# A change to a kernel

A Trainium2 kernel in raw Bass. Each change is traced through the code before it is run; then its result is given, and at the end why.

## The inputs

From the reference program:

~~~python
D_MODEL = 1024
BATCH = 1
SEQ = 1024
DEPTH = 2
DEC_BATCH = 8
DEC_SEQ = 4
PAST_LEN = 256
PAGE_SIZE = 128
HEAD_DIM = 64
RET_HEADS = 6
RET_WIDTH = RET_HEADS * HEAD_DIM
SB_HEADS = 6
SB_WIDTH = SB_HEADS * HEAD_DIM
CONV_WIDTH = 256
CONV_K = 31
MIX_WIDTH = RET_WIDTH + SB_WIDTH + CONV_WIDTH
IN_WIDTH = 4 * RET_WIDTH + 4 * SB_WIDTH + 3 * CONV_WIDTH
RET_CHUNK = 128
SB_BLOCK = 128
SB_BIAS_INIT = -5.0
ROPE_BASE = 10000.0
EPS = 1e-6
kernel_name = 'hybrid_retention_stickbreak_conformer_step'
_drawn_inputs = setup_inputs
def setup_inputs(seed: int = 0) -> dict:
    key = jax.random.key(seed)
    ks = jax.random.split(key, 20)
    n_pages = PAST_LEN // PAGE_SIZE
    n_used = DEC_BATCH * n_pages
    n_pool = n_used + n_used // 4
    f32 = jnp.float32
    nrm = lambda k, s: jax.random.normal(k, s, f32)
    page_table = jax.random.permutation(ks[0], n_pool)[:n_used].reshape(DEC_BATCH, n_pages).astype(jnp.int32)
    return {
        'x_prompt': nrm(ks[1], (BATCH, SEQ, D_MODEL)),
        'x_sample': nrm(ks[2], (DEC_BATCH, DEC_SEQ, D_MODEL)),
        'state_ret': nrm(ks[3], (DEPTH, DEC_BATCH, RET_HEADS, HEAD_DIM, HEAD_DIM)),
        'cache_k': nrm(ks[4], (DEPTH, n_pool, PAGE_SIZE, SB_HEADS, HEAD_DIM)),
        'cache_v': nrm(ks[5], (DEPTH, n_pool, PAGE_SIZE, SB_HEADS, HEAD_DIM)),
        'state_conv': 0.5 * nrm(ks[6], (DEPTH, DEC_BATCH, CONV_K - 1, CONV_WIDTH)),
        'page_table': page_table,
        'norm_pre': 1.0 + 0.05 * nrm(ks[7], (DEPTH, D_MODEL)),
        'w_in': nrm(ks[8], (DEPTH, D_MODEL, IN_WIDTH)) * D_MODEL ** -0.5,
        'ret_gn_w': 1.0 + 0.05 * nrm(ks[9], (DEPTH, RET_WIDTH)),
        'sb_bias': SB_BIAS_INIT + 0.1 * nrm(ks[17], (DEPTH, SB_HEADS)),
        'conv_dw_w': nrm(ks[10], (DEPTH, CONV_K, CONV_WIDTH)) * CONV_K ** -0.5,
        'conv_dw_b': 0.01 * nrm(ks[11], (DEPTH, CONV_WIDTH)),
        'conv_ln_w': 1.0 + 0.05 * nrm(ks[12], (DEPTH, CONV_WIDTH)),
        'conv_ln_b': 0.01 * nrm(ks[13], (DEPTH, CONV_WIDTH)),
        'conv_pw_w': nrm(ks[14], (DEPTH, CONV_WIDTH, CONV_WIDTH)) * CONV_WIDTH ** -0.5,
        'w_out': nrm(ks[15], (DEPTH, MIX_WIDTH, D_MODEL)) * MIX_WIDTH ** -0.5,
        'norm_post': 1.0 + 0.05 * nrm(ks[16], (DEPTH, D_MODEL)),
    }
def setup_inputs(seed=0):
    import zlib
    import numpy as np
    out = dict(_drawn_inputs(seed))
    spreads = {}
    factors = {'sb_bias': 8.0, 'conv_dw_b': 5.37, 'conv_ln_b': 8.0}
    for name, (base, spread) in spreads.items():
        noise = np.random.default_rng([zlib.crc32(name.encode()), seed]).standard_normal(out[name].shape)
        drawn = base * np.exp(spread * noise) if base else spread * noise
        out[name] = __import__('jax').numpy.asarray(drawn.astype(out[name].dtype))
    for name, factor in factors.items():
        out[name] = (out[name] * factor).astype(out[name].dtype)
    return out
~~~

## The kernel

This version passes the check below. Parts that the changes do not touch are left out, as marked.

~~~python
from contextlib import ExitStack
import numpy as np
import concourse.bass as bass
from concourse import mybir
F32 = mybir.dt.float32
F32R = mybir.dt.float32r
BF16 = mybir.dt.bfloat16
I32 = mybir.dt.int32
ALU = mybir.AluOpType
ACT = mybir.ActivationFunctionType
D_MODEL, SEQ, DEPTH = 1024, 1024, 2
DEC_BATCH, DEC_SEQ, PAST_LEN, PAGE = 8, 4, 256, 128
HEAD_DIM, HEADS, CONV_W, CONV_K = 64, 6, 256, 31
N_PAGES = PAST_LEN // PAGE
N_POOL = DEC_BATCH * N_PAGES * 5 // 4
ROPE_BASE, EPS = 10000.0, 1e-6
P = 128
KB = D_MODEL // P
NS = DEC_BATCH * DEC_SEQ
NT = SEQ + NS
CH = 3
CW = NT // CH
QB = SEQ // P
LAST = NT - P
PAIRS = HEADS // 2
CB = CONV_W // P
HIST = CONV_K - 1
FIRST_COLUMN = {"rq": 0, "rk": 3, "rv": 6, "rg": 9, "sq": 12, "sk": 15, "sv": 18, "sg": 21, "ca": 24, "cb": 26, "cg": 28}
MIX_SLOT = {"r": 0, "s": PAIRS, "c": 2 * PAIRS}
GLU_SLOT = [2, 5]
UNITS = []
for kb in range(QB):
    width = SEQ - kb * P
    parts = -(-width // 512)
    for i in range(parts):
        UNITS.append((kb, kb * P + i * (width // parts), width // parts))
NEVER = -(2.0 ** 100)
E_MAX = 2.0 ** 62
EXP_LN = "natural_log_exp_and_others"
C_ID, C_TRI, C_ONE, C_BLK, C_CH, C_ROT, C_CAUSAL, C_CAUSAL9, C_BATCH9, C_EPS = 0, 128, 256, 384, 512, 640, 768, 896, 928, 936
C_NEG = 937
C_ALL = C_NEG + P
D_Q, D_K, D_Q9, D_BOTH9, D_K9, D_STEP, D_STEP9 = 0, 256, 384, 448, 480, 608, 609
D_ALL = 610
V_PRE, V_POST, V_GN, V_BIAS, V_DW, V_DWB, V_LNW, V_LNB, V_PW = 0, 8, 16, 19, 25, 87, 89, 91, 93
V_ALL = 93 + CB * CONV_W
def shape_constants():
# ... lines 48 to 50 left out
    c[:, C_ID:C_ID + P] = np.eye(P)
    c[:, C_TRI:C_TRI + P] = -(i[:, None] >= i[None, :]).astype(f)
    c[:, C_ONE:C_ONE + P] = 1.0
    c[:, C_BLK:C_BLK + P] = (i[:, None] // HEAD_DIM == i[None, :] // HEAD_DIM) / HEAD_DIM
    c[:, C_CH:C_CH + P] = 1.0 / CONV_W
    half = HEAD_DIM // 2
    for m in range(P):
        if m % HEAD_DIM < half:
            c[m + half, C_ROT + m] = -1.0
        else:
            c[m - half, C_ROT + m] = 1.0
    c[:, C_CAUSAL:C_CAUSAL + P] = i[:, None] <= i[None, :]
    row = i - (P - NS)
    col = np.arange(NS)
    own = (row[:, None] >= 0) & (row[:, None] // DEC_SEQ == col[None, :] // DEC_SEQ)
    c[:, C_CAUSAL9:C_CAUSAL9 + NS] = own & (row[:, None] <= col[None, :])
    c[:, C_BATCH9:C_BATCH9 + DEC_BATCH] = (row[:, None] >= 0) & (row[:, None] // DEC_SEQ == np.arange(DEC_BATCH)[None, :])
# ... lines 68 to 71 left out
    ok = own & (row[:, None] < col[None, :])
    ok = np.repeat(ok.reshape(P, DEC_BATCH, 1, DEC_SEQ), 2, axis=2).reshape(P, 2 * NS)
    masks[:, P:] = np.where(ok, 0.0, NEVER)
    inv = np.power(f(ROPE_BASE), (-2.0 * np.arange(half, dtype=f) / HEAD_DIM).astype(f)).astype(f)
    pos = np.concatenate([np.arange(SEQ), PAST_LEN + np.arange(NS) % DEC_SEQ]).astype(f)
    angle = (inv[i % half][:, None] * pos[None, :]).astype(f).astype(np.float64)
    turn = np.stack([np.cos(angle), np.sin(angle)], 1).astype(f)
    d = np.zeros((PAIRS, P, D_ALL), f)
    for p in range(PAIRS):
        lg = np.log(1.0 - 2.0 ** (-5.0 - (2 * p + i // HEAD_DIM)))[:, None]
        t = np.arange(P)[None, :]
        q = np.exp((t + 1) * lg)
        q9 = np.exp((col[None, :] % DEC_SEQ + 1) * lg)
# ... lines 85 to 95 left out
    def __init__(self, sem, counts, complete):
        self.sem, self.counts, self.complete, self.n = sem, counts, complete, 0
    def mark(self, event, by=1):
        self.n += by
        self.counts[event] = self.n
        return by
    def alias(self, event):
        self.counts[event] = self.n
    def at(self, event):
        return self.counts[event] if self.complete else 1
def named_schedule():
    def project(name, j):
        return [("proj", (name, j), c) for c in range(CH)]
    def turned(name, p):
        a = project(name, p)
        return [a[0], a[1], ("rot", name, p, 0), a[2], ("rot", name, p, 1), ("rot", name, p, 2)]
    def values(name, p):
        return project(name, p) + [("vtok", name, p, j) for j in range(CH)]
    def retention_blocks(p):
        return turned("rq", p) + turned("rk", p) + values("rv", p)
    def stick_blocks(p):
        return project("sq", p) + project("sk", p) + values("sv", p)
    def retention(p):
        main = [[("att", p, n)] * (n <= QB) + [("ro", p, n - 1)] * (n > 0) for n in range(QB + 2)]
        return main + [[("ds9", p, 0)], [("ds9", p, 1)]]
    def group_norm(p):
        return [("gn_mean", p, 0), ("gn_mean", p, 1), ("gn_var", p, 0), ("gn_mean", p, 2), ("gn_var", p, 1), ("gn_var", p, 2)]
    def cost(step):
        return {"proj": 8, "taps": 2, "glu_rest": 2, "att": 3, "ro": 2, "ds9": 3, "gn_mean": 2, "gn_var": 2}.get(step[0], 2)
    def between(main, filler, weights=None):
        weights = weights or [1] * len(main)
        whole, out, done, spent, passed = sum(map(cost, filler)), [], 0, 0, 0
        for group, weight in zip(main, weights):
            out += group
            passed += weight
            while done < len(filler) and (spent + cost(filler[done]) / 2) * sum(weights) <= whole * passed:
                spent += cost(filler[done])
                out.append(filler[done])
                done += 1
        return out + filler[done:]
    def singly(steps):
        return [[x] for x in steps]
# ... lines 138 to 162 left out
        for u, (_, _, width) in enumerate(UNITS):
# ... lines 164 to 171 left out
    for c, step in enumerate(project("sg", PAIRS - 1)):
# ... lines 173 to 179 left out
BLOCKS = list(dict.fromkeys(step[1] for step in named_schedule() if step[0] == "proj"))
PROJ = BLOCKS[:-KB]
def schedule():
    return [("proj", BLOCKS.index(step[1]), step[2]) if step[0] == "proj" else step for step in named_schedule()]
def build(nc, io, counts):
    complete = bool(counts)
    STEPS = schedule()
    ctx = ExitStack()
    with ctx:
        def sb(name, shape, dt=F32):
            return ctx.enter_context(nc.sbuf_tensor(name, shape, dt))
        def bank(name):
            return ctx.enter_context(nc.psum_tensor(name, [P, 512], F32))
        sems = []
        def sig(name):
            sems.append(ctx.enter_context(nc.semaphore(name)))
            return Signal(sems[-1], counts.setdefault(name, {}), complete)
        H_hi = sb("H_hi", [P, KB, NT], F32R)
        H_lo = sb("H_lo", [P, KB, NT], F32R)
        MX = sb("MX", [P, KB, NT])
# ... lines 200 to 205 left out
        turn = sb("turn_sb", [P, 2, NT])
        decay = sb("decay_sb", [P, D_ALL])
        vec = sb("vec_sb", [P, V_ALL])
        pages = sb("pages", [1, DEC_BATCH * N_PAGES], I32)
        ret_q = sb("ret_q", [P, NT])
        sb_k = sb("sb_k", [P, NT])
        sb_q = sb("sb_q", [P, 2, NT])
        raw_rot = sb("raw_rot", [P, 2, CW])
        rot_a = sb("rot_a", [P, 2, CW])
        wide = sb("wide", [P, 4, CW])
        squares = wide[:, 2:4, :]
        gate = sb("gate", [P, NT])
        rstd = sb("rstd", [P, 1, CW])
        sumsq = sb_k[:].rearrange("p (c n) -> p c n", c=CH)
        state = sb("state", [P, P])
# ... lines 221 to 224 left out
        att = sb("att", [P, 2, 2, P])
# ... lines 226 to 232 left out
        def part(n, m):
            cuts.append(cuts[-1] + n * m)
            return attend[:, cuts[-2]:cuts[-1]].rearrange("p (n m) -> p n m", n=n)
# ... lines 236 to 245 left out
        ring = [bank("ring0"), bank("ring1")]
        Z = [bank(f"Z{i}") for i in range(4)]
        TOT, AV = bank("TOT"), bank("AV")
        SUM_X, SUM_Y = [z[:, 0:CW] for z in Z[:3]], [z[:, 0:CW] for z in (Z[3], TOT, AV)]
        def cc(a, n=P):
            return const[:, a:a + n]
        ident, negtri, ones, blk, ch_mean, rotm = (cc(a) for a in (C_ID, C_TRI, C_ONE, C_BLK, C_CH, C_ROT))
        causal, causal9, batch9, eps, negones = cc(C_CAUSAL), cc(C_CAUSAL9, NS), cc(C_BATCH9, DEC_BATCH), cc(C_EPS, 1), cc(C_NEG)
        def vv(a, n=1):
            return vec[:, a:a + n]
        pw = vec[:, V_PW:V_PW + CB * CONV_W].rearrange("p (k n) -> p k n", k=CB)
        def cs(c):
            return slice(c * CW, (c + 1) * CW)
# ... lines 259 to 262 left out
        U, B = len(UNITS), len(BLOCKS)
        z9 = Z[0][:, 0:6 * NS]
        def of_head(a, h):
            return a.rearrange("p (g h t) -> p g h t", h=2, t=DEC_SEQ)[:, :, h, :]
# ... lines 267 to 280 left out
        s_full = sig("s_full")
# ... lines 282 to 287 left out
        s_lo = {"dve": sig("s_lo_dve"), "pool": sig("s_lo_pool")}
        s_scaled = sig("s_scaled")
        s_new = {"dve": sig("s_new_dve"), "pool": sig("s_new_pool")}
        s_copy = sig("s_copy")
        s_sqo = sig("s_sqo")
        s_q = sig("s_q")
        s_rota = sig("s_rota")
        s_rotb = sig("s_rotb")
        s_rope = sig("s_rope")
        s_sig = sig("s_sig")
        s_glu = sig("s_glu")
        s_tap = sig("s_tap")
        s_mid = sig("s_mid")
# ... lines 301 to 323 left out
        LO_BY = {"norm": ["pool" if k in (0, 2, 3, 5, 6) else "dve" for k in range(KB)],
                 "split": ["pool" if k in (0, 3, 6) else "dve" for k in range(KB)]}
        NEW_BY = ["dve" if k in (2, 4, 7) else "pool" for k in range(KB)]
        def wait_lo(engine, src, c):
            for name, sg in s_lo.items():
                engine.wait_ge(sg.sem, sg.at((src, c, max(k for k in range(KB) if LO_BY[src][k] == name))))
        def wait_lo_of(engine, src, c, k):
            sg = s_lo[LO_BY[src][k]]
            engine.wait_ge(sg.sem, sg.at((src, c, k)))
        def wait_new(engine, c, k):
            sg = s_new[NEW_BY[k]]
            engine.wait_ge(sg.sem, sg.at((c, k)))
        s_pages, s_masks, s_turn = (ctx.enter_context(nc.semaphore(name)) for name in ("s_pages", "s_masks", "s_turn"))
        s_zero = ctx.enter_context(nc.semaphore("s_zero"))
        s_first_w = [ctx.enter_context(nc.semaphore(f"s_first_w{i}")) for i in range(2)]
        s_first_lo = [ctx.enter_context(nc.semaphore(f"s_first_lo{i}")) for i in range(2)]
        s_first_hi = ctx.enter_context(nc.semaphore("s_first_hi"))
        first_w = [w_raw[:], attend[:, 0:KB * P]]
        s_const = ctx.enter_context(nc.semaphore("s_const"))
        s_chunk = [ctx.enter_context(nc.semaphore(f"s_chunk{c}")) for c in range(CH)]
        s_first_square = ctx.enter_context(nc.semaphore("s_first_square"))
        s_first_sum = ctx.enter_context(nc.semaphore("s_first_sum"))
        with nc.Block() as block:
            @block.sync
            def _(sp):
                sp.dma_start(MX[:, :, cs(0)], io["xT"][:, :, cs(0)]).then_inc(s_chunk[0], 16)
                for i in range(2):
                    sp.dma_start(first_w[i], io["w"][i]).then_inc(s_first_w[i], 16)
                for c in range(1, CH):
                    sp.dma_start(MX[:, :, cs(c)], io["xT"][:, :, cs(c)]).then_inc(s_chunk[c], 16)
            @block.scalar
            def _(act):
# ... lines 356 to 366 left out
                act.dma_start(masks[:], io["masks"]).then_inc(s_masks, 16)
                act.dma_start(turn[:], io["turn"]).then_inc(s_turn, 16)
            @block.tensor
            def _(pe):
                pe.wait_ge(s_const, 16)
                for k in range(KB):
                    pe.wait_ge(s_first_square, k + 1)
                    nc.tensor.matmul(SUM_X[0], ones, wide[:, k % 4, :], start=(k == 0), stop=(k == KB - 1)).then_inc(s_first_sum, 1)
            @block.gpsimd
            def _(pool):
                pool.wait_ge(s_first_hi, 1)
                nc.gpsimd.tensor_tensor(w_lo[:, 0, :], first_w[0], w_hi[:, 0, :].bitcast(F32), ALU.subtract).then_inc(s_first_lo[0], 1)
                pool.wait_ge(s_first_lo[0], 1)
            @block.vector
            def _(dve):
                nc.vector.memset(sb_q[:], 0.0).then_inc(s_zero, 1)
                dve.wait_ge(s_const, 16)
                nc.vector.tensor_copy(ident_b[:], ident).then_inc(s_zero, 1)
                dve.wait_ge(s_zero, 2)
                dve.wait_ge(s_first_hi, 2)
                nc.vector.tensor_tensor(w_lo[:, 1, :], first_w[1], w_hi[:, 1, :].bitcast(F32), ALU.subtract).then_inc(s_first_lo[1], 1)
                dve.wait_ge(s_first_lo[1], 1)
        loop = ExitStack()
        l = loop.enter_context(nc.Fori(0, DEPTH))
        def of_layer(name, *more):
            a = io[name][bass.ds(l, 1)]
            names = "abcdef"[:len(a.shape) - 1]
            a = a.rearrange(f"z {' '.join(names)} -> (z {names[0]}) {' '.join(names[1:])}")
            for i in more:
                a = a[i]
            return a
        jobs = {}
        for step in STEPS:
            if step[0] in ("proj", "rot", "vtok", "att", "ro", "ds9", "gn_mean", "gn_var", "ln_mean", "ln_var"):
                jobs[step] = len(jobs)
            if step[0] == "pw":
                for b in range(CB):
                    jobs[("pw", b, step[1])] = len(jobs)
        in_order = list(jobs)
        def in_ring(job):
            return ring[jobs[job] % 2][:, 0:CW]
        def bank_of(job):
            return ring[jobs[job] % 2]
        def scores_of(p, n, w):
            return bank_of(("att", p, n))[:, 0:2 * P].rearrange("p (h w) -> p h w", h=2)[:, :, 0:w]
        def turned_keys(p, n):
            return bank_of(("att", p, n))[:, 2 * P:3 * P]
        def outputs_of(p, n):
            return bank_of(("ro", p, n))[:, 0:P]
        def increment(p, n):
            return bank_of(("ro", p, n))[:, P:2 * P]
        def drained(job):
            kind = job[0]
            if kind == "proj":
                name = BLOCKS[job[1]][0]
                s = {"sq": s_q, "rg": s_gate, "sg": s_gate, "cg": s_gate, "out": s_sqo}.get(name, s_copy)
            elif kind == "rot":
                s = s_rotb
            elif kind in ("vtok", "pw"):
                s = s_copy
            elif kind == "att":
                s, job = s_kd, job[1:]
            elif kind == "ro":
                s, job = s_roc, job[1:]
# ... lines 431 to 436 left out
            return s.sem, s.at(job)
        def job_of(name, j, c):
            return ("proj", BLOCKS.index((name, j)), c)
        rot_uses = [s for s in STEPS if s[0] == "rot"]
        sq_uses, root_uses, gate_uses = [], [], []
        for step in STEPS:
# ... lines 443 to 454 left out
        def low_part(engine, ops, src, c, k):
            x = wide[:, k % 4, :] if src == "norm" else xs[k][:, cs(c)]
            sg = s_lo[LO_BY[src][k]]
            engine.wait_ge(s_hhi.sem, s_hhi.at((src, c, k)))
            ops.tensor_tensor(H_lo[:, k, cs(c)], x, H_hi[:, k, cs(c)].bitcast(F32), ALU.subtract).then_inc(sg.sem, sg.mark((src, c, k)))
        def residual(engine, ops, c, k):
            x = xs[k][:, cs(c)]
            sg = s_new[NEW_BY[k]]
            engine.wait_ge(s_x[c].sem, s_x[c].at(c))
            engine.wait_ge(s_scaled.sem, s_scaled.at((c, k)))
            ops.tensor_tensor(x, x, old_x[:, k, cs(c)], ALU.add).then_inc(sg.sem, sg.mark((c, k)))
        def square_of_x(c, k):
            return raw_rot[:, k % 2, :] if c == 0 else first_squares[:, k, :]
# ... lines 468 to 470 left out
        def _(sp):
            def load_pair(p):
                if p > 0:
                    sp.wait_ge(s_st.sem, s_st.at((p - 1, QB, 1)))
                    sp.wait_ge(s_dec.sem, s_dec.at((p - 1, QB)))
                    sp.wait_ge(s_stout.sem, s_stout.at(p - 1))
                sp.dma_start(decay[:], io["decay"][p]).then_inc(s_decay.sem, s_decay.mark(p, 16))
                sp.dma_start(state9[:], of_layer("state_ret", p)).then_inc(s_state9.sem, s_state9.mark(p, 16))
            def load_pages(p, name, s):
                for i in range(DEC_BATCH * N_PAGES):
                    a = io[name][bass.ds(l, 1), bass.ds(page_ids[i], 1), p]
                    sp.dma_start(page[:, i, :], a.rearrange("z y p n -> (z y p) n")).then_inc(s.sem, s.mark(p, 16))
# ... lines 483 to 491 left out
            for step in STEPS:
                kind = step[0]
                if kind == "glu_rest":
                    sp.wait_ge(s_glu.sem, s_glu.at("rest"))
                    sp.wait_ge(s_hist.sem, s_hist.at("hist"))
                    for b in range(CB):
                        sp.dma_start(of_layer("conv_p")[:, b], glu[b][:, SEQ - HIST:SEQ]).then_inc(s_out.sem, s_out.mark("conv", 16))
                    sp.dma_start(of_layer("conv_s"), glu9[:, :, :, DEC_SEQ:]).then_inc(s_out.sem, s_out.mark("conv", 16))
                elif kind == "vtok" and step[1] == "sv" and step[3] == 0:
                    p = step[2]
                    sp.wait_ge(s_copy.sem, s_copy.at(job_of("sv", p, CH - 1)))
                    sp.dma_start(of_layer("k_rows", p), sb_k[:]).then_inc(s_vout.sem, s_vout.mark(p, 16))
                    sp.dma_start(of_layer("v_rows", p), v_rows[:]).then_inc(s_vout.sem, s_vout.mark(p, 16))
                elif kind == "ds9" and step[2] == 1:
                    p = step[1]
# ... lines 507 to 524 left out
                elif kind == "post":
                    c = step[1]
                    for k0 in (0, KB // 2):
                        for name, sg in s_new.items():
                            sp.wait_ge(sg.sem, sg.at((c, max(k for k in range(k0, k0 + KB // 2) if NEW_BY[k] == name))))
                        half = slice(k0, k0 + KB // 2)
                        sp.dma_start(io["yT"][:, half, cs(c)], MX[:, half, cs(c)]).then_inc(s_out.sem, s_out.mark("all", 16))
            sp.wait_ge(s_out.sem, s_out.at("all"))
            sp.wait_ge(s_stout.sem, s_stout.at(PAIRS - 1))
            sp.wait_ge(s_vout.sem, s_vout.at(PAIRS - 1))
        @block.tensor
        def _(pe):
            def claim(job):
                if jobs[job] >= 2:
                    pe.wait_ge(*drained(in_order[jobs[job] - 2]))
            for step in STEPS:
                kind = step[0]
                if kind == "root_y":
                    c = step[1]
                    pe.wait_ge(s_mid.sem, s_mid.at(("sum", KB - 1, c)))
                    nc.tensor.matmul(SUM_Y[c], ones, sumsq[:, c, :], start=True, stop=True).then_inc(s_sumy.sem, s_sumy.mark(c))
                elif kind == "proj":
                    i, c = step[1:]
# ... lines 548 to 551 left out
                    for k in range(KB):
                        if i == 0 or i == len(PROJ):
                            wait_lo_of(pe, "norm" if i == 0 else "split", c, k)
                        a, b = w_hi[:, i % 2, k * P:(k + 1) * P], w_lo[:, i % 2, k * P:(k + 1) * P]
                        x, y = H_hi[:, k, cs(c)], H_lo[:, k, cs(c)]
                        nc.tensor.matmul(in_ring(step), a, x, start=(k == 0), stop=False)
                        nc.tensor.matmul(in_ring(step), a, y, start=False, stop=False)
                        last = nc.tensor.matmul(in_ring(step), b, x, start=False, stop=(k == KB - 1))
                    last.then_inc(s_full.sem, s_full.mark(step))
                elif kind == "rot":
                    _, name, p, c = step
                    claim(step)
                    pe.wait_ge(s_copy.sem, s_copy.at(job_of(name, p, c)))
                    nc.tensor.matmul(in_ring(step), rotm, raw_rot[:, rot_uses.index(step) % 2, :], start=True, stop=True).then_inc(
                        s_full.sem, s_full.mark(step))
                elif kind == "vtok":
                    _, name, p, j = step
                    claim(step)
                    if j == 0:
                        pe.wait_ge(s_copy.sem, s_copy.at(job_of(name, p, CH - 1)))
                    for n in range(3 * j, 3 * j + 3):
                        t0 = n * P if n < QB else LAST
                        last = nc.tensor.transpose(ring[jobs[step] % 2][:, (n - 3 * j) * P:(n - 3 * j + 1) * P],
                                                   v_rows[:, t0:t0 + P], ident)
                    last.then_inc(s_full.sem, s_full.mark(step))
                elif kind == "att":
                    p, n = step[1:]
# ... lines 579 to 581 left out
                    nc.tensor.matmul(scores_of(p, n, w), kd[:, n % 2, :], qd[:, n % 2, :, 0:w], start=True, stop=True,
                                     skip_group_check=True)
                    nc.tensor.transpose(turned_keys(p, n), kd[:, n % 2, :], ident).then_inc(s_att.sem, s_att.mark((p, n)))
                elif kind == "ro":
                    p, n = step[1:]
                    w = P if n < QB else NS
                    claim(step)
                    if n == 0:
                        pe.wait_ge(s_copy.sem, s_copy.at(("vtok", "rv", p, CH - 1)))
                    else:
                        pe.wait_ge(s_st.sem, s_st.at((p, n - 1)))
# ... lines 593 to 608 left out
                    if n < QB:
                        pe.wait_ge(s_kd.sem, s_kd.at((p, n)))
                        nc.tensor.matmul(increment(p, n), kd_tok[:, n % 2, :], ret_v[:, n, :], start=True, stop=True,
                                         skip_group_check=True).then_inc(s_ds.sem, s_ds.mark((p, n)))
                elif kind == "ds9":
                    _, p, g = step
# ... lines 615 to 617 left out
                    nc.tensor.matmul(bank_of(step)[:, :], kd_tok[:, QB % 2, :], v_own[:].rearrange("p b e -> p (b e)"),
                                     start=True, stop=True).then_inc(s_ds.sem, s_ds.mark((p, QB, g)))
                elif kind in ("gn_mean", "gn_var"):
                    _, p, c = step
# ... lines 622 to 637 left out
                            pe.wait_ge(s_sqa.sem, s_sqa.at(("ln_var", c, b)))
# ... lines 639 to 692 left out
                        pe.wait_ge(s_copy.sem, s_copy.at(("vtok", "sv", p, CH - 1)))
# ... lines 694 to 746 left out
            def load_weights(i):
                if i > 2:
                    act.wait_ge(s_wlo.sem, s_wlo.at(i - 1))
                a = io["w"][bass.ds(l * len(BLOCKS) + i, 1)]
                act.dma_start(w_raw[:], a.rearrange("z p n -> (z p) n")).then_inc(s_w.sem, s_w.mark(i, 16))
            def weights_hi(i):
                act.wait_ge(s_w.sem, s_w.at(i))
                act.wait_ge(s_full.sem, s_full.at(("proj", i - 2, CH - 1)))
                nc.scalar.activation(w_hi[:, i % 2, :], w_raw[:], ACT.Copy).then_inc(s_whi.sem, s_whi.mark(i))
            def root(src, scale, use):
                n = root_uses.index(use)
                if n >= 1:
                    old = root_uses[n - 1]
                    act.wait_ge(s_mid.sem, s_mid.at(("root", n - 1)))
                nc.scalar.activation(rstd[:, 0, :], src, ACT.Ln, bias=eps, scale=scale).then_inc(s_ln.sem, s_ln.mark(use))
                act.wait_ge(s_ln.sem, s_ln.at(use))
                nc.scalar.activation(rstd[:, 0, :], rstd[:, 0, :], ACT.Exp, scale=-0.5).then_inc(
                    s_rstd.sem, s_rstd.mark(use))
            def root_of_row(sums, use, c):
                nc.scalar.activation(gate[:, cs(c)], sums[c], ACT.Ln, bias=eps, scale=1.0 / D_MODEL).then_inc(s_ln.sem, s_ln.mark((use, c)))
                act.wait_ge(s_ln.sem, s_ln.at((use, c)))
                nc.scalar.activation(gate[:, cs(c)], gate[:, cs(c)], ACT.Exp, scale=-0.5).then_inc(s_rstd.sem, s_rstd.mark((use, c)))
            def square_x(c, k):
                if c == 0:
                    wait_new(act, c, k)
                    if k >= 2:
                        act.wait_ge(s_sqm.sem, s_sqm.at((c, k - 2)))
                    else:
                        act.wait_ge(s_rope.sem, s_rope.at(rot_uses[-1]))
                elif c == 2:
                    act.wait_ge(s_sqm.sem, s_sqm.at((1, k)))
                if c > 0 and k == 0:
                    act.wait_ge(s_chunk[c], 16)
                nc.scalar.activation(square_of_x(c, k), xs[k][:, cs(c)], ACT.Square).then_inc(s_sqa.sem, s_sqa.mark(("x", c, k)))
            def square(src, use):
                n = sq_uses.index(use)
                if n < 2:
                    wait_lo(act, "norm", CH - 1)
                else:
                    old = sq_uses[n - 2]
                    act.wait_ge(s_full.sem, s_full.at(old if old[0] == "gn_var" else old[:2]))
                nc.scalar.activation(squares[:, n % 2, :], src, ACT.Square).then_inc(s_sqa.sem, s_sqa.mark(use))
            def gate_free(use):
                n = gate_uses.index(use)
                if n == 0:
                    act.wait_ge(s_hx.sem, s_hx.at((CH - 1, KB - 1)))
                else:
                    old = gate_uses[n - 1]
                    s = s_mid if old[0] == "ln_act" else (s_glu if old[0] == "cb" else s_mix)
                    act.wait_ge(s.sem, s.at(old))
            def sigmoid(src, use, **affine):
                nc.scalar.activation(gate[:], src, ACT.Sigmoid, **affine).then_inc(s_sig.sem, s_sig.mark(use))
                nc.scalar.preload_act_table_set(EXP_LN)
            def exp_scores(p, u):
                kb, q0, n = UNITS[u]
                if u >= 2:
                    act.wait_ge(s_za.sem, s_za.at((p, u - 2, 1)))
                    if UNITS[u - 2][0] > 0:
                        act.wait_ge(s_tot.sem, s_tot.at((p, u - 2)))
                elif p > 0:
                    act.wait_ge(s_tot.sem, s_tot.at((p - 1, U - 1)))
                for h in range(2):
                    act.wait_ge(s_z.sem, s_z.at((p, u, h)))
                    nc.scalar.activation(stop[:, (2 * u + h) % 4, 0:n], Z[2 * (u % 2) + h][:, 0:n], ACT.Exp,
                                         bias=vv(V_BIAS + 2 * p + h)).then_inc(s_e.sem, s_e.mark((p, u, h)))
            def ln_scores(p, u):
                n = UNITS[u][2]
                for h in range(2):
                    s = stop[:, (2 * u + h) % 4, 0:n]
                    act.wait_ge(s_min.sem, s_min.at((p, u, h)))
                    nc.scalar.activation(s, s, ACT.Ln, bias=1.0).then_inc(s_l.sem, s_l.mark((p, u, h)))
# ... lines 818 to 889 left out
                            act.wait_ge(s_full.sem, s_full.at(("gn_var", PAIRS - 1, CH - 1)))
# ... lines 891 to 1004 left out
        def _(dve):
            def softplus(p, u):
                n = UNITS[u][2]
                for h in range(2):
                    s = stop[:, (2 * u + h) % 4, 0:n]
                    dve.wait_ge(s_l.sem, s_l.at((p, u, h)))
                    nc.vector.scalar_tensor_tensor(out=s, in0=Z[2 * (u % 2) + h][:, 0:n], scalar=vv(V_BIAS + 2 * p + h), in1=s,
                                                   op0=ALU.add, op1=ALU.max).then_inc(s_sp.sem, s_sp.mark((p, u, h)))
            dve.wait_ge(s_vec.sem, s_vec.at("vec"))
            for step in STEPS:
# ... lines 1015 to 1031 left out
                elif kind == "proj":
# ... lines 1033 to 1035 left out
                    if name == "sq":
                        if j > 0 and c == 0:
                            dve.wait_ge(s_z.sem, s_z.at((j - 1, "sample")))
                        dve.wait_ge(s_full.sem, s_full.at(step))
                        for h in range(2):
                            r = slice(64 * h, 64 * h + 64)
                            last = nc.vector.tensor_scalar(sb_q[r, h, cs(c)], src[r], HEAD_DIM ** -0.5, None, ALU.mult)
                        last.then_inc(s_q.sem, s_q.mark(step))
                    elif name == "cb" and c == CH - 1:
                        dve.wait_ge(s_sig.sem, s_sig.at((name, j)))
                        nc.vector.tensor_tensor(glu[j], glu[j], gate[:], ALU.mult).then_inc(s_glu.sem, s_glu.mark((name, j)))
                    elif name in ("rg", "sg", "cg"):
                        k = j + {"rg": 0, "sg": PAIRS, "cg": 2 * PAIRS}[name]
# ... lines 1049 to 1053 left out
                        else:
                            dve.wait_ge(s_copy.sem, s_copy.at(("pw", j, c)))
                        final = (name, j) == ("sg", PAIRS - 1)
                        left = s_sig if final else s_copy
# ... lines 1058 to 1063 left out
                        if final:
                            dve.wait_ge(s_gate.sem, s_gate.at(step))
                            nc.vector.tensor_tensor(x, x, gate[:, cs(c)], ALU.mult).then_inc(s_mix.sem, s_mix.mark(step))
                        elif c == CH - 1:
                            dve.wait_ge(s_gate.sem, s_gate.at(step))
                            dve.wait_ge(s_sig.sem, s_sig.at((name, j)))
                            nc.vector.tensor_tensor(xs[k], xs[k], gate[:], ALU.mult).then_inc(s_mix.sem, s_mix.mark((name, j)))
                    elif name == "out":
                        dve.wait_ge(s_sqo.sem, s_sqo.at(step))
# ... lines 1073 to 1077 left out
                        else:
                            dve.wait_ge(s_mid.sem, s_mid.at(("sum", j - 1, c)))
                            nc.vector.tensor_tensor(sumsq[:, c, :], sumsq[:, c, :], s, ALU.add).then_inc(
                                s_mid.sem, s_mid.mark(("sum", j, c)))
                elif kind == "rot":
                    _, name, p, c = step
                    n = rot_uses.index(step)
                    dve.wait_ge(s_full.sem, s_full.at(step))
                    dve.wait_ge(s_rota.sem, s_rota.at(step))
                    if n == 0:
                        dve.wait_ge(s_turn, 16)
                    nc.vector.tensor_tensor(raw_rot[:, n % 2, :], in_ring(step), turn[:, 1, cs(c)], ALU.mult).then_inc(
                        s_rotb.sem, s_rotb.mark(step))
                    dve.wait_ge(s_rotb.sem, s_rotb.at(step))
                    if p > 0 and c == 0:
                        dve.wait_ge(s_dec.sem, s_dec.at((p - 1, QB)))
                    to = ret_q if name == "rq" else ret_k
                    nc.vector.tensor_tensor(to[:, cs(c)], rot_a[:, n % 2, :], raw_rot[:, n % 2, :], ALU.add).then_inc(
                        s_rope.sem, s_rope.mark(step))
                elif kind == "glu_rest":
                    dve.wait_ge(s_glu.sem, s_glu.at(("cb", CB - 1)))
                    for b in range(CB):
                        last = nc.vector.tensor_copy(glu9[:, b, :, HIST:], glu[b][:, SEQ:NT].rearrange("p (b t) -> p b t", b=DEC_BATCH))
                    last.then_inc(s_glu.sem, s_glu.mark("rest"))
# ... lines 1102 to 1131 left out
                elif kind == "ro" and step[2] < QB:
                    p, n = step[1:]
                    if n == 0:
# ... lines 1135 to 1138 left out
                        nc.vector.scalar_tensor_tensor(out=state[:], in0=increment(p, n), scalar=decay[:, D_STEP:D_STEP + 1], in1=blk,
                                                       op0=ALU.mult, op1=ALU.mult).then_inc(
                            s_st.sem, s_st.mark((p, n)))
                        s_st.alias((p, n, "sum"))
                    else:
                        dve.wait_ge(s_ds.sem, s_ds.at((p, n)))
                        dve.wait_ge(s_st.sem, s_st.at((p, n - 1)))
                        nc.vector.tensor_tensor(state[:], state[:], increment(p, n), ALU.add).then_inc(s_st.sem, s_st.mark((p, n, "sum")))
                        dve.wait_ge(s_st.sem, s_st.at((p, n, "sum")))
                        nc.vector.scalar_tensor_tensor(out=state[:], in0=state[:], scalar=decay[:, D_STEP:D_STEP + 1], in1=blk,
# ... lines 1149 to 1169 left out
                    dve.wait_ge(s_mid.sem, s_mid.at(("gn_mean", p, c)))
# ... lines 1171 to 1183 left out
                    dve.wait_ge(s_mid.sem, s_mid.at(("ln_mean", c)))
# ... lines 1185 to 1239 left out
                elif kind == "post":
                    c = step[1]
                    dve.wait_ge(s_rstd.sem, s_rstd.at(("y", c)))
                    for k in range(KB):
                        x = xs[k][:, cs(c)]
                        nc.vector.scalar_tensor_tensor(out=x, in0=x, scalar=vv(V_POST + k), in1=gate[:, cs(c)], op0=ALU.mult,
                                                       op1=ALU.mult).then_inc(s_scaled.sem, s_scaled.mark((c, k)))
                        if NEW_BY[k] == "dve":
                            residual(dve, nc.vector, c, k)
        @block.gpsimd
        def _(pool):
            def weights_lo(i):
                pool.wait_ge(s_whi.sem, s_whi.at(i))
                pool.wait_ge(s_full.sem, s_full.at(("proj", i - 2, CH - 1)))
                nc.gpsimd.tensor_tensor(w_lo[:, i % 2, :], w_raw[:], w_hi[:, i % 2, :].bitcast(F32), ALU.subtract).then_inc(
                    s_wlo.sem, s_wlo.mark(i))
            def decays(p, n):
                if n > QB:
                    return
                if n >= 2:
                    pool.wait_ge(s_ro.sem, s_ro.at((p, n - 2)))
                elif p > 0:
                    pool.wait_ge(s_ro.sem, s_ro.at((p - 1, QB)))
                a, b, w = (n * P, n * P, P) if n < QB else (SEQ, LAST, NS)
                dq, dk = (D_Q, D_K) if n < QB else (D_Q9, D_K9)
                nc.gpsimd.tensor_tensor(qd[:, n % 2, :, 0:w], ret_q[:, a:a + w].unsqueeze(1).to_broadcast([P, 2, w]),
                                        decay[:, dq:dq + 2 * w].rearrange("p (h w) -> p h w", h=2), ALU.mult)
                if n == QB:
                    nc.gpsimd.tensor_tensor(qd9, ret_q[:, a:a + w], decay[:, D_BOTH9:D_BOTH9 + NS], ALU.mult)
                nc.gpsimd.tensor_tensor(kd[:, n % 2, :], ret_k[:, b:b + P], decay[:, dk:dk + P], ALU.mult).then_inc(
                    s_dec.sem, s_dec.mark((p, n)))
            for step in STEPS:
                kind = step[0]
                if kind == "proj":
                    i, c = step[1:]
                    name, j = BLOCKS[i]
                    if c == 0 and 2 <= i < B - 1:
                        weights_lo(i + 1)
                    if (i, c) in ((0, 2), (B - 2, 2)):
                        weights_lo(i + 2)
                    if name in ("rq", "rk"):
                        use = ("rot", name, j, c)
                        n = rot_uses.index(use)
                        if n >= 2:
                            pool.wait_ge(s_rope.sem, s_rope.at(rot_uses[n - 2]))
                        if n == 0:
                            pool.wait_ge(s_turn, 16)
                        pool.wait_ge(s_copy.sem, s_copy.at(step))
                        nc.gpsimd.tensor_tensor(rot_a[:, n % 2, :], raw_rot[:, n % 2, :], turn[:, 0, cs(c)], ALU.mult).then_inc(
                            s_rota.sem, s_rota.mark(use))
                elif kind == "att":
                    p, n = step[1:]
                    if n == 0:
                        pool.wait_ge(s_decay.sem, s_decay.at(p))
                        pool.wait_ge(s_rope.sem, s_rope.at(("rot", "rk", p, CH - 1)))
                        decays(p, 0)
                    decays(p, n + 1)
                elif kind == "ds9":
                    _, p, g = step
                    pool.wait_ge(s_copy.sem, s_copy.at(("vtok", "rv", p, CH - 1)))
                    if g == 1:
                        pool.wait_ge(s_ds.sem, s_ds.at((p, QB, 0)))
                    elif p > 0:
                        pool.wait_ge(s_ds.sem, s_ds.at((p - 1, QB, 1)))
                    else:
                        wait_lo(pool, "norm", CH - 1)
                    nc.gpsimd.tensor_tensor(v_own[:], ret_v[:, QB, :].unsqueeze(1).to_broadcast([P, 4, P]),
                                            batch9[:, 4 * g:4 * g + 4].unsqueeze(2).to_broadcast([P, 4, P]),
                                            ALU.mult).then_inc(s_own.sem, s_own.mark((p, g)))
                elif kind == "score":
                    p, u = step[1:]
                    n = UNITS[u][2]
                    for h in range(2):
                        s = stop[:, (2 * u + h) % 4, 0:n]
                        pool.wait_ge(s_e.sem, s_e.at((p, u, h)))
                        nc.gpsimd.tensor_scalar(s, s, E_MAX, None, ALU.min).then_inc(s_min.sem, s_min.mark((p, u, h)))
                elif kind == "post":
                    c = step[1]
# ... lines 1318 to 1326 left out
                elif kind == "sample_z":
                    p = step[1]
                    pool.wait_ge(s_e.sem, s_e.at((p, "sample")))
                    nc.gpsimd.tensor_scalar(stop9[:], stop9[:], E_MAX, None, ALU.min).then_inc(s_min.sem, s_min.mark((p, "sample")))
        layer.close()
        nums = [x.num for x in sems]
# ... lines 1333 to 1336 left out
def kernel(x_prompt, x_sample, state_ret, cache_k, cache_v, state_conv, page_table,
# ... lines 1338 to 1341 left out
    L, B, D = DEPTH, DEC_BATCH, HEAD_DIM
# ... lines 1343 to 1346 left out
    def by_partition(a):
        return a.reshape(L, -1, P).transpose(0, 2, 1)
# ... lines 1349 to 1364 left out
    const, masks, turn, decay = shape_constants()
# ... lines 1366 to 1382 left out
    def assemble(counts):
        nc = bacc.Bacc("TRN2", target_bir_lowering=False, num_devices=1, dynamic_dma_scratch_size=1024)
        io = {k: nc.dram_tensor(f"in_{k}", v.shape, mybir.dt.from_np(v.dtype), kind="ExternalInput").ap() for k, v in ins.items()}
        io |= {k: nc.dram_tensor(f"out_{k}", v, F32, kind="ExternalOutput").ap() for k, v in outs.items()}
        build(nc, io, counts)
        return nc
# ... lines 1389 to 1394 left out
    sp = got["state_p"].reshape(L, PAIRS, 2, D, 2, D)
    sp = np.stack([sp[:, :, h, :, h, :] for h in range(2)], 2).reshape(L, 1, HEADS, D, D)
# ... lines 1397 to 1399 left out
    def rows(a):
        a = a.transpose(0, 3, 1, 2).reshape(L, NT, HEADS, D)
        return a[:, :SEQ].reshape(L, 1, SEQ, HEADS, D), a[:, SEQ:].reshape(L, B, DEC_SEQ, HEADS, D)
# ... lines 1403 to 1408 left out
~~~

## The check

Each version is built for the chip and then run in the instruction-level simulator with its race detector on. The run must end, and the outputs must be finite and agree with the reference within bounds. A version can fail by a data race, a semaphore race, a deadlock, NaN or inf, wrong values, a read of memory that it has not written, or a refusal by the build. The simulator fills memory that was never written with NaN and refuses most reads of bytes that still belong to an earlier tile.

## Change 1, to the kernel above

~~~diff
--- before.py
+++ after.py
@@ -37,8 +37,8 @@
 NEVER = -(2.0 ** 100)
 E_MAX = 2.0 ** 62
 EXP_LN = "natural_log_exp_and_others"
-C_ID, C_TRI, C_ONE, C_BLK, C_CH, C_ROT, C_CAUSAL, C_CAUSAL9, C_BATCH9, C_EPS = 0, 128, 256, 384, 512, 640, 768, 896, 928, 936
-C_NEG = 937
+C_ID, C_TRI, C_ONE, C_BLK, C_CH, C_CAUSAL, C_CAUSAL9, C_BATCH9, C_EPS = 0, 128, 256, 384, 512, 640, 768, 800, 808
+C_NEG = 809
 C_ALL = C_NEG + P
 D_Q, D_K, D_Q9, D_BOTH9, D_K9, D_STEP, D_STEP9 = 0, 256, 384, 448, 480, 608, 609
 D_ALL = 610
@@ -54,11 +54,6 @@
     c[:, C_BLK:C_BLK + P] = (i[:, None] // HEAD_DIM == i[None, :] // HEAD_DIM) / HEAD_DIM
     c[:, C_CH:C_CH + P] = 1.0 / CONV_W
     half = HEAD_DIM // 2
-    for m in range(P):
-        if m % HEAD_DIM < half:
-            c[m + half, C_ROT + m] = -1.0
-        else:
-            c[m - half, C_ROT + m] = 1.0
     c[:, C_CAUSAL:C_CAUSAL + P] = i[:, None] <= i[None, :]
     row = i - (P - NS)
     col = np.arange(NS)
@@ -75,7 +70,8 @@
     inv = np.power(f(ROPE_BASE), (-2.0 * np.arange(half, dtype=f) / HEAD_DIM).astype(f)).astype(f)
     pos = np.concatenate([np.arange(SEQ), PAST_LEN + np.arange(NS) % DEC_SEQ]).astype(f)
     angle = (inv[i % half][:, None] * pos[None, :]).astype(f).astype(np.float64)
-    turn = np.stack([np.cos(angle), np.sin(angle)], 1).astype(f)
+    side = np.where(i % HEAD_DIM < half, -1.0, 1.0)[:, None]
+    turn = np.stack([np.cos(angle), side * np.sin(angle)], 1).astype(f)
     d = np.zeros((PAIRS, P, D_ALL), f)
     for p in range(PAIRS):
         lg = np.log(1.0 - 2.0 ** (-5.0 - (2 * p + i // HEAD_DIM)))[:, None]
@@ -211,7 +207,7 @@
         sb_k = sb("sb_k", [P, NT])
         sb_q = sb("sb_q", [P, 2, NT])
         raw_rot = sb("raw_rot", [P, 2, CW])
-        rot_a = sb("rot_a", [P, 2, CW])
+        swapped = sb("swapped", [P, 2, CW])
         wide = sb("wide", [P, 4, CW])
         squares = wide[:, 2:4, :]
         gate = sb("gate", [P, NT])
@@ -249,7 +245,7 @@
         SUM_X, SUM_Y = [z[:, 0:CW] for z in Z[:3]], [z[:, 0:CW] for z in (Z[3], TOT, AV)]
         def cc(a, n=P):
             return const[:, a:a + n]
-        ident, negtri, ones, blk, ch_mean, rotm = (cc(a) for a in (C_ID, C_TRI, C_ONE, C_BLK, C_CH, C_ROT))
+        ident, negtri, ones, blk, ch_mean = (cc(a) for a in (C_ID, C_TRI, C_ONE, C_BLK, C_CH))
         causal, causal9, batch9, eps, negones = cc(C_CAUSAL), cc(C_CAUSAL9, NS), cc(C_BATCH9, DEC_BATCH), cc(C_EPS, 1), cc(C_NEG)
         def vv(a, n=1):
             return vec[:, a:a + n]
@@ -291,6 +287,7 @@
         s_copy = sig("s_copy")
         s_sqo = sig("s_sqo")
         s_q = sig("s_q")
+        s_swap = [sig("s_swap0"), sig("s_swap1")]
         s_rota = sig("s_rota")
         s_rotb = sig("s_rotb")
         s_rope = sig("s_rope")
@@ -397,7 +394,7 @@
             return a
         jobs = {}
         for step in STEPS:
-            if step[0] in ("proj", "rot", "vtok", "att", "ro", "ds9", "gn_mean", "gn_var", "ln_mean", "ln_var"):
+            if step[0] in ("proj", "vtok", "att", "ro", "ds9", "gn_mean", "gn_var", "ln_mean", "ln_var"):
                 jobs[step] = len(jobs)
             if step[0] == "pw":
                 for b in range(CB):
@@ -420,8 +417,6 @@
             if kind == "proj":
                 name = BLOCKS[job[1]][0]
                 s = {"sq": s_q, "rg": s_gate, "sg": s_gate, "cg": s_gate, "out": s_sqo}.get(name, s_copy)
-            elif kind == "rot":
-                s = s_rotb
             elif kind in ("vtok", "pw"):
                 s = s_copy
             elif kind == "att":
@@ -497,6 +492,17 @@
                     for b in range(CB):
                         sp.dma_start(of_layer("conv_p")[:, b], glu[b][:, SEQ - HIST:SEQ]).then_inc(s_out.sem, s_out.mark("conv", 16))
                     sp.dma_start(of_layer("conv_s"), glu9[:, :, :, DEC_SEQ:]).then_inc(s_out.sem, s_out.mark("conv", 16))
+                elif kind == "rot":
+                    _, name, p, c = step
+                    n = rot_uses.index(step)
+                    if n >= 2:
+                        sp.wait_ge(s_rope.sem, s_rope.at(rot_uses[n - 2]))
+                    sp.wait_ge(s_copy.sem, s_copy.at(job_of(name, p, c)))
+                    half = HEAD_DIM // 2
+                    for a in range(0, P, HEAD_DIM):
+                        for to, of in ((a, a + half), (a + half, a)):
+                            sp.dma_start(swapped[to:to + half, n % 2, :], raw_rot[of:of + half, n % 2, :]).then_inc(
+                                s_swap[n % 2].sem, s_swap[n % 2].mark(step, 16))
                 elif kind == "vtok" and step[1] == "sv" and step[3] == 0:
                     p = step[2]
                     sp.wait_ge(s_copy.sem, s_copy.at(job_of("sv", p, CH - 1)))
@@ -558,12 +564,6 @@
                         nc.tensor.matmul(in_ring(step), a, y, start=False, stop=False)
                         last = nc.tensor.matmul(in_ring(step), b, x, start=False, stop=(k == KB - 1))
                     last.then_inc(s_full.sem, s_full.mark(step))
-                elif kind == "rot":
-                    _, name, p, c = step
-                    claim(step)
-                    pe.wait_ge(s_copy.sem, s_copy.at(job_of(name, p, c)))
-                    nc.tensor.matmul(in_ring(step), rotm, raw_rot[:, rot_uses.index(step) % 2, :], start=True, stop=True).then_inc(
-                        s_full.sem, s_full.mark(step))
                 elif kind == "vtok":
                     _, name, p, j = step
                     claim(step)
@@ -1082,17 +1082,17 @@
                 elif kind == "rot":
                     _, name, p, c = step
                     n = rot_uses.index(step)
-                    dve.wait_ge(s_full.sem, s_full.at(step))
-                    dve.wait_ge(s_rota.sem, s_rota.at(step))
                     if n == 0:
                         dve.wait_ge(s_turn, 16)
-                    nc.vector.tensor_tensor(raw_rot[:, n % 2, :], in_ring(step), turn[:, 1, cs(c)], ALU.mult).then_inc(
+                    dve.wait_ge(s_swap[n % 2].sem, s_swap[n % 2].at(step))
+                    nc.vector.tensor_tensor(raw_rot[:, n % 2, :], raw_rot[:, n % 2, :], turn[:, 0, cs(c)], ALU.mult).then_inc(
                         s_rotb.sem, s_rotb.mark(step))
                     dve.wait_ge(s_rotb.sem, s_rotb.at(step))
+                    dve.wait_ge(s_rota.sem, s_rota.at(step))
                     if p > 0 and c == 0:
                         dve.wait_ge(s_dec.sem, s_dec.at((p - 1, QB)))
                     to = ret_q if name == "rq" else ret_k
-                    nc.vector.tensor_tensor(to[:, cs(c)], rot_a[:, n % 2, :], raw_rot[:, n % 2, :], ALU.add).then_inc(
+                    nc.vector.tensor_tensor(to[:, cs(c)], swapped[:, n % 2, :], raw_rot[:, n % 2, :], ALU.add).then_inc(
                         s_rope.sem, s_rope.mark(step))
                 elif kind == "glu_rest":
                     dve.wait_ge(s_glu.sem, s_glu.at(("cb", CB - 1)))
@@ -1277,16 +1277,14 @@
                         weights_lo(i + 1)
                     if (i, c) in ((0, 2), (B - 2, 2)):
                         weights_lo(i + 2)
-                    if name in ("rq", "rk"):
-                        use = ("rot", name, j, c)
-                        n = rot_uses.index(use)
-                        if n >= 2:
-                            pool.wait_ge(s_rope.sem, s_rope.at(rot_uses[n - 2]))
-                        if n == 0:
-                            pool.wait_ge(s_turn, 16)
-                        pool.wait_ge(s_copy.sem, s_copy.at(step))
-                        nc.gpsimd.tensor_tensor(rot_a[:, n % 2, :], raw_rot[:, n % 2, :], turn[:, 0, cs(c)], ALU.mult).then_inc(
-                            s_rota.sem, s_rota.mark(use))
+                elif kind == "rot":
+                    c = step[3]
+                    n = rot_uses.index(step)
+                    if n == 0:
+                        pool.wait_ge(s_turn, 16)
+                    pool.wait_ge(s_swap[n % 2].sem, s_swap[n % 2].at(step))
+                    nc.gpsimd.tensor_tensor(swapped[:, n % 2, :], swapped[:, n % 2, :], turn[:, 1, cs(c)], ALU.mult).then_inc(
+                        s_rota.sem, s_rota.mark(step))
                 elif kind == "att":
                     p, n = step[1:]
                     if n == 0:
~~~

### Trace

1. The hunks, in order.
- Constants: `C_ROT` goes, and `C_CAUSAL` to `C_NEG` move to 640, 768, 800, 808, 809.
- `shape_constants`: the loop filling the rotation matrix goes. `turn` slot 1 becomes `side * np.sin(angle)`.
- Buffers: `rot_a` becomes `swapped`, same shape [128, 2, 352] fp32. `rotm` is dropped.
- Semaphores: `s_swap0` and `s_swap1` are added.
- `jobs` and `drained` lose "rot", so the ring numbering shifts.
- SP gains a "rot" branch: four SBUF-to-SBUF DMAs per use, raw_rot to swapped.
- PE loses its "rot" matmul, with its claim and `s_copy` wait.
- DVE "rot": multiplies raw_rot in place by `turn[:, 0]`, then adds `swapped`.
- Pool: work moves from the "proj" step to the "rot" step and multiplies swapped in place by `turn[:, 1]`.

2. Constant columns: causal occupies 640..767, causal9 32 columns 768..799, batch9 8 columns 800..807, eps 808, negones 809..936, and `C_ALL` = 937. There is no overlap. The table shrinks by 512 bytes per partition and swapped replaces rot_a byte for byte, so space does not grow. The fill lines for eps and neg are left out (68 to 71).

3. Does the arithmetic keep its sign? The old matrix had `c[m + half, C_ROT + m] = -1.0` for m % 64 < 32, so output row m was -raw[m+32]; otherwise it was +raw[m-32]. The DMA pairs for a=0 are (to 0, of 32) and (to 32, of 0); for a=64, (64, 96) and (96, 64). All 128 rows are written, and row m holds its partner. `side` is -1 for m % 64 < 32 and +1 otherwise. Then swapped·side·sin + raw·cos equals the old value. Slot 0 (cos) goes to raw_rot and slot 1 to swapped, so the two slots are not exchanged.

4. DMA operands: each is [32 partitions, 352 fp32], with partitions taken from dim 0 and a contiguous last dim of 1408 bytes. It is a plain copy issued from SP, which needs no cast or transpose. Source and destination are different tensors, so nothing overlaps. Both compute instructions take two SBUF inputs starting at partition 0, so no different-quadrant case arises on Vector.

5. Semaphore counts: four calls of `mark(step, 16)` give 64 per use on that parity, and `counts[step]` keeps the last. n=0 is 64 on s_swap0, n=1 is 64 on s_swap1, n=2 is 128 on s_swap0. There are 2·3·3 = 18 uses, so n=17 ends at 576 on s_swap1. Could increments of n+2 satisfy a wait for n? The Trainium skill's DMA page warns that DMAs sharing a semaphore can fill each other's counts. Here the wait needs the full total of all four, and n+2 is held by `sp.wait_ge(s_rope.sem, s_rope.at(rot_uses[n - 2]))`. s_rope(n) follows DVE's own s_swap wait and its `s_rota` wait; s_rota(n) follows Pool's s_swap wait. Both waiters have therefore passed before any further increment.

6. Memory order for one slot.
- raw_rot[n%2] is written by the projection's copy, marked s_copy. SP waits on `s_copy.at(job_of(name, p, c))` before reading it.
- DVE overwrites raw_rot only after `s_swap` reaches the full count. At that count all four DMAs have landed, so their reads are over.
- Pool overwrites swapped after the same count.
- DVE's add waits for `s_rotb` (its own product, which needs the semaphore) and `s_rota` (Pool's product).
- The next DMA into this slot waits on s_rope, marked by that add, so write-after-read and write-after-write on swapped are both covered.

7. The next copy into raw_rot sits in lines left out. The old DVE add already read raw_rot and marked s_rope, so the old copy had to wait at least for that. The new readers, the DMAs, finish before s_rope through DVE's wait. `square_x` with c == 0 waits on `s_rope.at(rot_uses[-1])`, which closes its later reuse of raw_rot.

8. First use of turn: DVE and Pool each wait `s_turn, 16` at n == 0, and both factors come from that one transfer. Pool's wait now stands in the rot branch ahead of its multiply, so it still precedes the read.

9. Ring renumbering. `in_ring` and `claim` both derive from the same `jobs`, so bank j%2 still has j-2 as its last user. Proj rq c=2 now claims rq c=0, drained by s_copy rather than meeting a rot job. No rot operand uses `in_ring` any more. Neighbouring proj jobs pair differently, and the rest of `drained` is left out (431 to 436). Its visible part gives each job a signal of its own. No printed wait uses `s_full.at` of a rot.

10. Waits that vanished. PE lost s_copy for raw_rot together with the rot matmul that read it. DVE lost s_full(rot), needed for the PSUM read and for PE's rot read of raw_rot, both gone. ret_q and ret_k overwrites keep `s_dec.at((p - 1, QB))`, and qd and kd reads keep Pool's wait on s_rope of rk, CH-1.

11. Does any engine wait in a circle? The order is a0, a1, rot0, a2, rot1, rot2.
- First trip: SP at rot0 waits copy(a0), and Pool and DVE wait on SP. Copy(a2) into slot 0 can then follow s_rope(0); rot2 (n=2) waits on the same s_rope(0), already behind DVE.
- Middle trip, rq of p=1, c=0 (n=6): SP needs s_rope(4), and DVE also needs s_dec(0, QB). The old Pool at that block's c=2 waited for s_rope of the same rot 0 before moving on, so the schedule must already put the s_dec producer first.
- Pool at att n=0 waits s_rope of the last rk rot. Could that rot now lie after att on Pool's queue? The old PE issued the rot matmul and the att matmul in one stream, and att needs kd made from ret_k, so rot precedes att in STEPS.
- Last trip, n=17: Pool, SP and DVE all reach it through events of earlier steps.

12. SP is the engine newly made blocking. Its printed waits sit at or after their producers: sv copies come before vtok sv, and `load_pair(p)` needs s_st and s_dec of pair p-1 and its own s_stout. Lines 483 to 491 and 507 to 524 are left out, so a wait there on an event that needs a later rot cannot be excluded. Nothing printed shows one. ACT's `load_weights` is issued on ACT's own stream.

13. At the layer's end `sig` has put both new semaphores into `sems`, from which `nums` is formed. Their last increments were waited on by DVE and Pool, so no s_swap increment remains in flight; the clear itself is left out.

14. Forecast: no fault is met in the printed code. The riskiest new access is the in-place overwrite of raw_rot while four DMAs read it, closed by `dve.wait_ge(s_swap[n % 2].sem, s_swap[n % 2].at(step))` at the full multiple of 64. What remains is a possible stall of SP through an unseen wait, and that is only possible. The version is expected to pass.

Verdict before the run: it passes the check (chance of passing: 84 in 100).

### Result

The version passed the check. It also gave the right result on a Trainium2 chip.

## Why change 1 passed

A near version failed with a semaphore race:

~~~text
SemaphoreRace: SP (I-444) increments semaphore 132:s_swap from 64 to 80 and is not ordered after DVE (I-7172)'s wait for it >= 64, which can be met by SP (I-439) (incremented it to 16), SP (I-440) (incremented it to 32), SP (I-441) (incremented it to 48), SP (I-442) (incremented it to 64) and also by SP (I-440) (incremented it to 32), SP (I-441) (incremented it to 48), SP (I-442) (incremented it to 64) and this update: on hardware the wait may pass after either.
~~~

From that version to this one:

~~~diff
--- before.py
+++ after.py
@@ -288,5 +288,5 @@
         s_sqo = sig("s_sqo")
         s_q = sig("s_q")
-        s_swap = sig("s_swap")
+        s_swap = [sig("s_swap0"), sig("s_swap1")]
         s_rota = sig("s_rota")
         s_rotb = sig("s_rotb")
@@ -503,5 +503,5 @@
                         for to, of in ((a, a + half), (a + half, a)):
                             sp.dma_start(swapped[to:to + half, n % 2, :], raw_rot[of:of + half, n % 2, :]).then_inc(
-                                s_swap.sem, s_swap.mark(step, 16))
+                                s_swap[n % 2].sem, s_swap[n % 2].mark(step, 16))
                 elif kind == "vtok" and step[1] == "sv" and step[3] == 0:
                     p = step[2]
@@ -1085,5 +1085,5 @@
                     if n == 0:
                         dve.wait_ge(s_turn, 16)
-                    dve.wait_ge(s_swap.sem, s_swap.at(step))
+                    dve.wait_ge(s_swap[n % 2].sem, s_swap[n % 2].at(step))
                     nc.vector.tensor_tensor(raw_rot[:, n % 2, :], raw_rot[:, n % 2, :], turn[:, 0, cs(c)], ALU.mult).then_inc(
                         s_rotb.sem, s_rotb.mark(step))
@@ -1283,5 +1283,5 @@
                     if n == 0:
                         pool.wait_ge(s_turn, 16)
-                    pool.wait_ge(s_swap.sem, s_swap.at(step))
+                    pool.wait_ge(s_swap[n % 2].sem, s_swap[n % 2].at(step))
                     nc.gpsimd.tensor_tensor(swapped[:, n % 2, :], swapped[:, n % 2, :], turn[:, 1, cs(c)], ALU.mult).then_inc(
                         s_rota.sem, s_rota.mark(step))
~~~

The place most easily broken is the completion count of the swap DMAs. Each use issues four DMAs of 16, so 64 per use, and SP makes a use wait for an earlier use only for `if n >= 2`, by `s_rope.at(rot_uses[n - 2])`. Nothing makes use 1 wait for use 0.

In the near version both uses raised one `s_swap`. The message shows it: DVE I-7172 waits for >= 64, meant for SP I-439 to I-442, but I-440 to I-442 plus I-444 (from 64 to 80) can also meet it. I-439's rows could then be missing. The lines that differ give each parity its own semaphore, `s_swap[n % 2]`. Now the next increment on a semaphore comes from use n+2, which follows `s_rope` of use n. DVE marks that after its own `s_swap` wait and after `s_rota`, which Pool marks after its `s_swap` wait.

The deciding rule is in the Trainium skill's DMA page (one semaphore per in-flight slot, not one per stream) and in the message. The near version on a chip: not run.

The trace in hindsight. The forecast was right. Step 5 decided it: it asked whether another use's increments could fill the count and closed it with the `s_rope` wait for n-2. Its totals recount: 18 uses, 64 each, 576 at n=17.

Step 9 is false at "rather than meeting a rot job". By `turned`, the old order in pairs 0 and 1 was a[0], a[1], rot 0, a[2], so a[2] claimed two jobs back, a[1], a projection; now it claims a[0]. The same step is also false at "gives each job a signal of its own": in the printed `drained`, `s_copy` serves several kinds of projection as well as vtok and pw, and `s_gate` serves rg, sg and cg; what each job has of its own is the count from `s.at(job)`.

Steps 7, 11 and 12 rested in part on left-out lines: the copy into `raw_rot`, the order of the schedule, SP's unseen waits. The pass settles the doubt about SP stalling, and the chip result agrees.

To carry over. When a change issues DMAs into two alternating slots, check whether the next slot's increments can land on the same semaphore while ordered neither after the earlier slot's wait nor after the increments that this wait counts; if they can, give each in-flight slot its own semaphore, and find the wait that holds back that slot's next use.
